# A change to a kernel

A Trainium2 kernel in raw Bass. Each change is traced through the code before it is run; then its result is given, and at the end why.

## The inputs

From the reference program:

~~~python
D_MODEL = 1024
BATCH = 1
SEQ = 4096
DEPTH = 1
DEC_BATCH = 8
DEC_SEQ = 16
PAST_LEN = 1024
CHUNK = 64
SSD_WIDTH = D_MODEL // 2
SSD_HEAD_DIM = 64
SSD_HEADS = SSD_WIDTH // SSD_HEAD_DIM
SSD_GROUPS = 2
SSD_HEADS_PER_GROUP = SSD_HEADS // SSD_GROUPS
SSD_STATE = 128
CONV_WIDTH = 4
CONV_DIM = SSD_WIDTH + 2 * SSD_GROUPS * SSD_STATE
GMLP_WIDTH = D_MODEL - SSD_WIDTH
GMLP_GROUPS = 8
GMLP_GROUP_DIM = GMLP_WIDTH // GMLP_GROUPS
GMLP_CHUNK = 128
IN_PROJ = SSD_WIDTH + CONV_DIM + SSD_HEADS + 2 * GMLP_WIDTH
N_EXPERT_GROUPS = 4
EXPERTS_PER_GROUP = 8
N_EXPERTS = N_EXPERT_GROUPS * EXPERTS_PER_GROUP
TOP_K_IN_GROUP = 2
D_EXPERT = 256
MOE_BLOCK = 128
EPS = 1e-6
kernel_name = "hybrid_ssd_gmlp_hmoe_stream_step"
~~~

The reference program's inputs, by name, type and shape:

~~~text
x_prompt: float32 [1, 4096, 1024]
x_sample: float32 [8, 16, 1024]
cache_conv: float32 [1, 8, 3, 1024]
state_ssm: float32 [1, 8, 8, 64, 128]
norm1_g: float32 [1, 1024]
w_in: float32 [1, 1024, 2568]
conv_w: float32 [1, 4, 1024]
conv_b: float32 [1, 1024]
dt_bias: float32 [1, 8]
a_log: float32 [1, 8]
d_skip: float32 [1, 8]
ssm_norm_g: float32 [1, 512]
ln_v_g: float32 [1, 512]
ln_v_b: float32 [1, 512]
w_spatial: float32 [1, 8, 128, 128]
b_spatial: float32 [1, 8, 128]
w_out: float32 [1, 1024, 1024]
norm2_g: float32 [1, 1024]
w_router_group: float32 [1, 1024, 4]
b_router_group: float32 [1, 4]
w_router_expert: float32 [1, 1024, 32]
b_router_expert: float32 [1, 32]
w_gate: float32 [1, 32, 1024, 256]
w_up: float32 [1, 32, 1024, 256]
w_down: float32 [1, 32, 256, 1024]
final_norm_g: float32 [1024]
~~~

## The kernel

This version passes the check below. Parts that the changes do not touch are left out, as marked.

~~~python
from contextlib import ExitStack
import concourse.bass as bass
from concourse import mybir
F32 = mybir.dt.float32
I32 = mybir.dt.int32
U32 = mybir.dt.uint32
ALU = mybir.AluOpType
ACT = mybir.ActivationFunctionType
AX = mybir.AxisListType
P = 128
D = 1024
KD = D // P
SEQ = 4096
NP = SEQ // P
NT = NP + 1
T = NT * P
SB, SL = 8, 16
H, HD = 8, 64
G, N = 2, 128
W = H * HD
CD = W + 2 * G * N
CB = CD // P
CW = 4
INP = W + CD + H + 2 * W
COL_Z, COL_X, COL_DT, COL_GU, COL_GV = 0, W, W + CD, W + CD + H, W + CD + H + W
# ... lines 26 to 31 left out
R_SG = R_BSP + H
R_BSS = R_SG + W // P
NROW = R_BSS + H
# ... lines 35 to 52 left out
        self.before, self.per_turn = self.base + self.n, per_turn
# ... lines 54 to 58 left out
def after(eng, sem, n):
    if isinstance(n, int) and n <= 0:
        return
    eng.wait_ge(sem, n)
DVE_TURN, POOL_TURN = 102, 32
def build(nc, x_prompt, x_sample, cache_conv, state_ssm, norm1_g, w_in, conv_w, conv_b, dt_bias, a_log,
# ... lines 65 to 68 left out
    with ctx:
# ... lines 70 to 80 left out
        arena = sb("arena", [P, ARENA])
# ... lines 82 to 84 left out
        tri = sb("tri", [P, P])
        stri = sb("stri", [P, P])
        tri_s = sb("tri_s", [P, P])
# ... lines 88 to 97 left out
        small_b = sb("small_b", [P, 3 * H])
        dtb_b, alog_b, dsk_b = (small_b[:, k * H:(k + 1) * H] for k in range(3))
        aneg_b = sb("aneg_b", [P, H])
        rb_b = sb("rb_b", [P, NR])
        wr_sb = sb("wr_sb", [P, KD, NR])
        wsT = sb("wsT", [P, H, P])
# ... lines 104 to 115 left out
        zz = [sb("zz", [P, W])] * 2
        gv = sb("gv", [P, W])
        dec = sb("dec", [P, H, P])
# ... lines 119 to 126 left out
        h2 = sb("h2", [P, D])
        rows = h2[0:NROW, 0:P]
        iota_i = ycat[:, 0:NR + 1 + NBLK].bitcast(I32)
        dt_t = sb("dt_t", [P, H])
        adt = sb("adt", [P, H])
        dtw = sb("dtw", [P, 8, H])
        e_in = sb("e_in", [P, 3 * H])
        e_out = sb("e_out", [P, 3 * H])
# ... lines 135 to 149 left out
        picks = sb("picks", [P, NT, 6])
        pend_i = sb("pend_i", [P, NE], I32)
        tab = sb("tab", [P, 3, NBLK], I32)
        rowpos = sb("rowpos", [P, NT, 2], I32)
# ... lines 154 to 157 left out
        PB = [ps(f"PB{u}", [P, 512]) for u in range(2)]
# ... lines 159 to 161 left out
        MB = ps("MB", [P, 512])
        dt_p, acs_p, tot_p = MB[:, 0:H], MB[:, H:2 * H], MB[:, 2 * H:3 * H]
# ... lines 164 to 166 left out
        names = """started consts w_scaled eout_a cols_full cols_out ws_full ws_out states_zero
            xsq_ready xr_ready x_scaled xT_full xT_out
            proj0 proj1 proj_gv proj_gu proj_z xbc0_out xbc1_out gv_out gu_out z_out
            xbcT_full xbcT_out halo_saved conv_done zs_ready xc_ready cb_done xb_full xb_out
            dt_done dt_read lg_read cb_read rank_read dtneg_ready dtexp_ready dtrec_ready dt_ready trid_ready acs_done bcast_done
            ein_ready eout_ready seg_done decay_ready dec_ready xw_ready
            mixed_done bn_ready vr_ready v_ready ycat_hi
            ydiag_done yoff_done states_done state_ready gated_ready ysq_ready yr_ready ycat_ready
            ycT_full ycT_out out0 out1 x2_half x2_ready x2sq_ready x2r_ready h2_ready
            h2T_full h2T_out logits_done gexin_ready gexout_ready pick_ready rank_done slots_ready
            smp_zero smp_cache_T smp_cache_out smp_ws_T smp_ws_out smp_st_T smp_st_out smp_masks smp_dec_full
            smp_dec_out smp_new stateT_full stateT_out
# ... lines 179 to 188 left out
        smp_cache_loaded, smp_st_loaded, smp_ws_loaded = sem("smp_cache_loaded"), sem("smp_st_loaded"), sem("smp_ws_loaded")
# ... lines 190 to 203 left out
        def at_tile(tiles, t):
            if isinstance(t, int):
                return tiles[t, :, :]
            return tiles[bass.ds(t, 1), :, :].rearrange("a p d -> (a p) d")
        def input_tile(t):
            if isinstance(t, int) and t == NP:
# ... lines 210 to 221 left out
        wsT_s = take(H * P).rearrange("p (h t) -> p h t", h=H)
        ws_nat = take(H * P).rearrange("p (h t) -> p h t", h=H)
# ... lines 224 to 234 left out
        pickk = take(2 * NT).rearrange("p (t a) -> p t a", a=2)
        pos_t = take(2 * NT * NE).rearrange("p (t e) -> p t e", e=NE)
# ... lines 237 to 245 left out
        class Turn:
            def __init__(self, j, u):
                self.j, self.u = j, u
                self.i = 2 * j + u
                n = self.i if isinstance(self.i, int) else None
                self.first, self.sample, self.end = n == 0, n == NP, n == NT
                self.prev = not self.first
                self.next, self.next2, self.next3 = (n is None or n + k <= NP for k in (1, 2, 3))
        def over_tiles(eng, turn, steps=None, per_turn=0):
            turn(Turn(0, 0))
            turn(Turn(0, 1))
            last = NP // 2 - 2
# ... lines 258 to 266 left out
            for i in range(2 * last, NT + 1):
                turn(Turn(i // 2, i % 2))
        def transpose8(pe, src, waits, done):
            for b in range(2):
                for sm, n in waits(b):
                    after(pe, s[sm], n)
                for k in range(4):
                    mm = nc.tensor.transpose(TB[b][:, k, :], src(4 * b + k), ident[:])
                mm.then_inc(s[done], 1)
        def block_of(t):
            return lambda c: t[:, c * P:(c + 1) * P]
        def project(pe, u, out, col, n, done, waits):
            for sm, v in waits:
                pe.wait_ge(s[sm], v)
            for k in range(KD):
                mm = nc.tensor.matmul(out, hT[u][:, k, :], w_in_sb[:, k, col:col + n], start=k == 0, stop=k == KD - 1)
            mm.then_inc(s[done], 1)
        def pe_turn(pe, tn):
# ... lines 285 to 289 left out
            if tn.sample:
                pe_sample_setup(pe)
            before = (lambda b: [("xT_out", 3 + b)]) if tn.first else \
                (lambda b: [("smp_st_out", SB - 1 + b)]) if tn.sample else (lambda b: [("ycT_out", 2 * i - 1 + b)])
            transpose8(pe, block_of(xbc), lambda b: [(f"xbc{b}_out", i + 1)] + before(b), "xbcT_full")
            cum, tot = (tri_s, blk_s) if tn.sample else (tri, ones)
            pe.wait_ge(s["dt_ready"], i + 1)
            pe.wait_ge(s["dt_read"], i + 1)
            nc.tensor.matmul(acs_p, cum[:], adt[:], start=True, stop=True)
            nc.tensor.matmul(tot_p, tot[:], adt[:], start=True, stop=True).then_inc(s["acs_done"], 1)
            pe.wait_ge(s["trid_ready"], i + 1)
            pe.wait_ge(s["state_ready"], i + 1)
            if tn.sample:
                pe.wait_ge(s["smp_cache_out"], 2)
            for b in range(2):
                mm = nc.tensor.matmul(SS[:, b, :], tot[:], flat(dec[:, half(b), :]), start=True, stop=True)
            mm.then_inc(s["bcast_done"], 1)
            if tn.next:
# ... lines 308 to 317 stand in the diff
            for b in range(2):
                pe.wait_ge(*((s["xbcT_out"], 1 + b) if tn.first else (s["h2T_out"], 2 * i - 1 + b)))
                for k in range(4 - 2 * b):
                    mm = nc.tensor.transpose(TB[b][:, k, :], xc[:, 4 * b + k, :], ident[:])
                mm.then_inc(s["xb_full"], 1)
            if tn.next:
# ... lines 324 to 330 stand in the diff
                pe.wait_ge(s["ws_out"], 2)
            ws = wsT_s if tn.sample else wsT
            for h in range(H):
                c = slice(h * HD, (h + 1) * HD)
                mm = nc.tensor.matmul(PB[0][:, c], ws[:, h, :], gv[:, c], start=True, stop=True)
# ... lines 336 to 338 left out
            after(pe, s["gated_ready"], i)
            for h in range(H):
                c = slice(h * HD, (h + 1) * HD)
                mm = nc.tensor.matmul(YB[:, c], dec[:, h, :], xdt[:, c], start=True, stop=True)
            mm.then_inc(s["ydiag_done"], 1)
            if tn.sample:
                pe_sample_states(pe)
            else:
                for g in range(G):
                    c = slice(g * 256, (g + 1) * 256)
                    mm = nc.tensor.matmul(SS[:, 0, c], xc[:, 6 + g, :], state[:, c], start=True, stop=True)
                mm.then_inc(s["yoff_done"], 1)
                for g in range(G):
                    c = slice(g * 256, (g + 1) * 256)
                    mm = nc.tensor.matmul(SS[:, 1, c], btok[:, g * N:(g + 1) * N], xw[:, c], start=True, stop=True)
# ... lines 354 to 369 stand in the diff
            for b in range(2):
                if tn.next:
                    pe.wait_ge(s[("gu_out", "z_out")[b]], i + 2)
                else:
                    pe.wait_ge(*((s["ycat_hi"], i + 1) if b == 0 else (s["x2_half"], 2 * i)))
                for k in range(KD):
# ... lines 376 to 392 stand in the diff
            pe.wait_ge(smp_cache_loaded, 16)
            pe.wait_ge(s["state_ready"], NP + 1)
            R = SB * (CW - 1)
            for c in range(CB):
                mm = nc.tensor.transpose(SS[:, c // 4, (c % 4) * R:(c % 4 + 1) * R], cache_sb[0:R, c * P:(c + 1) * P],
# ... lines 398 to 400 left out
            transpose8(pe, lambda c: ws_nat[:, c, :], lambda b: [("ycT_out", 2 * NP - 1 + b)], "smp_ws_T")
# ... lines 402 to 407 left out
        def pe_sample_states(pe):
            pe.wait_ge(s["smp_masks"], 3)
            pe.wait_ge(s["smp_st_out"], SB)
            pe.wait_ge(s["seg_done"], NP + 1)
            for g in range(G):
                for q in range(SB):
# ... lines 414 to 420 stand in the diff
            for n in range(8):
                after(pe, s["smp_new"], n)
# ... lines 423 to 429 stand in the diff
                if k == 0:
                    mm.then_inc(s["dn_full"], 1)
            mm.then_inc(s["stateT_full"], 1)
        def pe_phase1(pe):
            pe.wait_ge(s["consts"], 1)
            pe.wait_ge(s["x_scaled"], 1)
            transpose8(pe, block_of(x_in[0]), lambda b: [], "xT_full")
# ... lines 437 to 444 left out
            transpose8(pe, block_of(x_in[1]), lambda b: [("xT_out", 1 + b)], "xT_full")
            pe.wait_ge(s["w_scaled"], 1)
            project(pe, 0, PB[0][:, :], COL_X, 512, "proj0", [("xT_out", 2)])
            project(pe, 0, PB[1][:, :], COL_X + 512, 512, "proj1", [])
            project(pe, 0, PB[0][:, :], COL_GU, 512, "proj_gu", [("xbc0_out", 1)])
            project(pe, 0, PB[1][:, :], COL_GV, 512, "proj_gv", [("xbc1_out", 1)])
            project(pe, 0, dt_p, COL_DT, H, "dt_done", [("cols_out", 1)])
            project(pe, 0, PB[1][:, :], COL_Z, 512, "proj_z", [("gv_out", 1)])
            pe.wait_ge(s["ws_out"], 2)
            over_tiles(pe, lambda tn: pe_turn(pe, tn))
        def act_turn(act, tn):
# ... lines 456 to 460 left out
            if tn.sample:
                act_sample_setup(act)
            for b in range(2):
                act.wait_ge(s["xbcT_full"], 2 * i + 1 + b)
                if tn.sample:
                    for k in range(4):
                        ins = nc.scalar.activation(xT_s[:, 4 * b + k, :, CW - 1:],
                                                   TB[b][:, k, :].rearrange("p (q l) -> p q l", q=SB), ACT.Copy)
                else:
                    act.wait_ge(s["halo_saved"], i + 1)
                    ins = nc.scalar.activation(xT[:, half(b), CW - 1:], TB[b][:, :, :], ACT.Copy)
                ins.then_inc(s["xbcT_out"], 1)
            act.wait_ge(s["z_out"], i + 1)
            nc.scalar.activation(zz[u][:, :], zz[u][:, :], ACT.Silu).then_inc(s["zs_ready"], 1)
            if tn.next:
                act.wait_ge(s["proj0"], i + 2)
                if isinstance(i, int) and i == NP - 1:
                    act.wait_ge(convp_stored, 16)
                nc.scalar.activation(xbc[:, 0:512], PB[0][:, :], ACT.Copy).then_inc(s["xbc0_out"], 1)
            act.wait_ge(s["conv_done"], i + 1)
            nc.scalar.activation(xc[:, :, :], xc[:, :, :], ACT.Silu).then_inc(s["xc_ready"], 1)
            act.wait_ge(s["ein_ready"], i + 1)
# ... lines 483 to 485 left out
            nc.scalar.activation(dec[:, :, :], dec[:, :, :], ACT.Exp).then_inc(s["decay_ready"], 1)
            if tn.prev:
                act_h2T(act, i)
            act.wait_ge(s["xb_full"], 2 * i + 1)
            after(act, s["gated_ready"], i)
            nc.scalar.activation(xtok[:, :], flat(TB[0][:, :, :]), ACT.Copy).then_inc(s["xb_out"], 1)
            act.wait_ge(s["xb_full"], 2 * i + 2)
            after(act, s["states_done"], i)
            nc.scalar.activation(btok[:, :], flat(TB[1][:, 0:2, :]), ACT.Copy).then_inc(s["xb_out"], 1)
            if tn.next:
                act.wait_ge(s["proj1"], i + 2)
                nc.scalar.activation(xbc[:, 512:], PB[1][:, :], ACT.Copy).then_inc(s["xbc1_out"], 1)
            if tn.prev:
# ... lines 499 to 502 left out
            if tn.sample:
                act.wait_ge(s["smp_dec_full"], 1)
                nc.scalar.activation(st_dec, sd_p, ACT.Exp).then_inc(s["smp_dec_out"], 1)
            act.wait_ge(s["gated_ready"], i + 1)
            for g in range(G):
                c = slice(g * 256, (g + 1) * 256)
                ins = nc.scalar.activation(tmp[:, c], yb[:, c], ACT.Square, accum_out=sq[:, 2 + g:3 + g])
            ins.then_inc(s["ysq_ready"], 1)
            if tn.next:
                act.wait_ge(s["proj_gv"], i + 2)
                act.wait_ge(s["mixed_done"], i + 1)
# ... lines 514 to 521 stand in the diff
                act.wait_ge(s["dtneg_ready"], i + 2)
                nc.scalar.activation(dtw[:, 2, :], dtw[:, 1, :], ACT.Exp).then_inc(s["dtexp_ready"], 1)
            for b in range(2):
# ... lines 525 to 530 stand in the diff
            nc.scalar.activation(h2[:, :], x_res[u][:, :], ACT.Square, accum_out=sq[:, 1:2]).then_inc(s["x2sq_ready"], 1)
        def act_xsq(act, j, u):
            act.wait_ge(x_loaded[u], 16 * (j + 1))
            nc.scalar.activation(flat(hT[u][:, :, :]), x_in[u][:, :], ACT.Square, accum_out=sq[:, 0:1]).then_inc(s["xsq_ready"], 1)
        def act_xT(act, t, u):
            for b in range(2):
                act.wait_ge(s["xT_full"], 2 * t + 1 + b)
                nc.scalar.activation(hT[u][:, half(b), :], TB[b][:, :, :], ACT.Copy).then_inc(s["xT_out"], 1)
        def act_h2T(act, i):
            for b in range(2):
                act.wait_ge(s["h2T_full"], 2 * i - 1 + b)
                nc.scalar.activation(tT[:, half(b), :], TB[b][:, :, :], ACT.Copy).then_inc(s["h2T_out"], 1)
        def act_sample_setup(act):
            R = SB * (CW - 1)
            act.wait_ge(s["smp_cache_T"], 1)
            for b in range(2):
                for k in range(4):
                    ins = nc.scalar.activation(xT_s[:, 4 * b + k, :, 0:CW - 1],
                                               SS[:, b, k * R:(k + 1) * R].rearrange("p (q l) -> p q l", q=SB), ACT.Copy)
                ins.then_inc(s["smp_cache_out"], 1)
            for q in range(SB):
                act.wait_ge(s["smp_st_T"], q + 1)
                nc.scalar.activation(st_T[:, q, :], flat(TB[q % 2][:, :, :]), ACT.Copy).then_inc(s["smp_st_out"], 1)
        def act_end(act):
            act_h2T(act, NT)
            act.wait_ge(s["gexin_ready"], NT)
            nc.scalar.activation(gexo[:, :], gex[:, :], ACT.Exp).then_inc(s["gexout_ready"], 1)
            act.wait_ge(s["stateT_full"], 1)
            nc.scalar.activation(tmp[:, :], YB[:, :], ACT.Copy).then_inc(s["stateT_out"], 1)
        def act_phase1(act):
# ... lines 561 to 568 left out
            nc.scalar.activation(xbc[:, 0:512], PB[0][:, :], ACT.Copy).then_inc(s["xbc0_out"], 1)
            act.wait_ge(s["proj1"], 1)
            nc.scalar.activation(xbc[:, 512:], PB[1][:, :], ACT.Copy).then_inc(s["xbc1_out"], 1)
            act.wait_ge(s["proj_gu"], 1)
            nc.scalar.activation(gu[0][:, :], PB[0][:, :], ACT.Gelu_apprx_tanh).then_inc(s["gu_out"], 1)
            act.wait_ge(s["proj_gv"], 1)
            nc.scalar.activation(gv[:, :], PB[1][:, :], ACT.Gelu_apprx_tanh).then_inc(s["gv_out"], 1)
            act.wait_ge(s["dtneg_ready"], 1)
            nc.scalar.activation(dtw[:, 2, :], dtw[:, 1, :], ACT.Exp).then_inc(s["dtexp_ready"], 1)
            act.wait_ge(s["proj_z"], 1)
            nc.scalar.activation(zz[0][:, :], PB[1][:, :], ACT.Copy).then_inc(s["z_out"], 1)
            over_tiles(act, lambda tn: act_turn(act, tn))
        V = nc.vector
        def per_head(ap):
            return ap.rearrange("p (h a) -> p h a", a=1).broadcast_to([P, H, HD])
        def heads(ap):
            return ap.rearrange("p (h d) -> p h d", h=H)
        def dve_turn(dve, st, tn):
            i, j, u = tn.i, tn.j, tn.u
            v = 1 - u
            if tn.end:
                dve_route(dve, st, NT)
                dve_slots(dve, st, NT)
                return
            if tn.sample:
                for b in range(2):
                    dve.wait_ge(s["smp_ws_T"], b + 1)
                    V.tensor_tensor(wsT_s[:, half(b), :], TB[b][:, :, :], over(tri_s, 4), ALU.mult).then_inc(s["smp_ws_out"], 1)
            dve.wait_ge(s["xbcT_out"], 2 * (i + 1))
            tap = cols[:, R_CW:R_CW + CW * CB].rearrange("p (w b) -> p w b", w=CW)
            for w in range(CW - 1, -1, -1):
                for c in range(CB):
                    if tn.sample:
# ... lines 602 to 612 left out
            V.tensor_copy(xT[:, :, 0:CW - 1], xT[:, :, P:]).then_inc(s["halo_saved"], 1)
            dve.wait_ge(s["acs_done"], i + 1)
            st.link(V.tensor_copy(e_in[:, 0:2 * H], MB[:, H:3 * H]))
            V.tensor_tensor(e_in[:, 2 * H:], e_in[:, H:2 * H], e_in[:, 0:H], ALU.subtract).then_inc(s["ein_ready"], 1)
            dve.wait_ge(s["bcast_done"], i + 1)
            for h in range(H):
# ... lines 619 to 626 stand in the diff
            dve.wait_ge(s["cb_read"], i + 1)
            dve.wait_ge(s["decay_ready"], i + 1)
            for g in range(G):
                ins = V.tensor_tensor(dec[:, half(g), :], dec[:, half(g), :],
                                      cbm[:, g:g + 1, :].broadcast_to([P, 4, P]), ALU.mult)
            ins.then_inc(s["dec_ready"], 1)
            dve.wait_ge(s["xb_out"], 2 * (i + 1))
            dve.wait_ge(s["eout_ready"], i + 1)
            st.link(V.tensor_tensor(heads(xdt[:, :]), heads(xtok[:, :]), per_head(dt_t[:, :]), ALU.mult))
            V.tensor_tensor(heads(xw[:, :]), heads(xdt[:, :]), per_head(e_out[:, 2 * H:]), ALU.mult).then_inc(s["xw_ready"], 1)
            st.inc(V.tensor_tensor(heads(yb[:, :]), heads(xtok[:, :]), per_head(dsk_b), ALU.mult))
# ... lines 638 to 644 stand in the diff
            b0 = R_BSS if tn.sample else R_BSP
            st.link(V.tensor_tensor(heads(tmp[:, :]), heads(PB[0][:, :]), per_head(cols[:, b0:b0 + H]), ALU.add))
            V.tensor_tensor(ycat[:, W:], tmp[:, :], gu[u][:, :], ALU.mult).then_inc(s["ycat_hi"], 1)
            dve.wait_ge(s["ydiag_done"], i + 1)
            dve.wait_ge(s["ycat_hi"], i + 1)
            st.inc(V.tensor_tensor(yb[:, :], yb[:, :], YB[:, :], ALU.add))
            dve.wait_ge(s["yoff_done"], i + 1)
            st.link(V.tensor_tensor(heads(tmp[:, :]), heads(SS[:, 0, :]), per_head(e_out[:, 0:H]), ALU.mult))
            st.link(V.tensor_tensor(yb[:, :], yb[:, :], tmp[:, :], ALU.add))
            dve.wait_ge(s["zs_ready"], i + 1)
            V.tensor_tensor(yb[:, :], yb[:, :], zz[u][:, :], ALU.mult).then_inc(s["gated_ready"], 1)
            if tn.sample:
                dve_sample_states(dve, st)
            else:
# ... lines 659 to 672 stand in the diff
                dve.wait_ge(s[f"out{b}"], i + 1)
                V.tensor_tensor(x_res[u][:, c], x_res[u][:, c], PB[b][:, :], ALU.add).then_inc(s["x2_half"], 1)
            dve.wait_ge(s["x2_half"], 2 * (i + 1))
            dve.wait_ge(s["x2r_ready"], i + 1)
            V.scalar_tensor_tensor(out=h2[:, :], in0=x_res[u][:, :], scalar=rs[:, 1:2], in1=g2_b[:, :],
                                   op0=ALU.mult, op1=ALU.mult).then_inc(s["h2_ready"], 1)
        def over(mask, n):
            return mask[:, :].rearrange("p (a t) -> p a t", a=1).broadcast_to([P, n, P])
# ... lines 681 to 683 left out
        def dve_v(dve, st, t):
            dve.wait_ge(s["gv_out"], t + 1)
            st.inc(V.bn_stats(bn6[:, :], gv[:, :]))
            st.wait()
            if not isinstance(t, int):
# ... lines 689 to 694 left out
        def dve_dt(dve, st, t):
            dve.wait_ge(s["dt_done"], t + 1)
            V.tensor_tensor(dtw[:, 0, :], dt_p, dtb_b, ALU.add).then_inc(s["dt_read"], 1)
            dve.wait_ge(s["dt_read"], t + 1)
            V.scalar_tensor_tensor(out=dtw[:, 1, :], in0=dtw[:, 0, :], scalar=-1.0, in1=dtw[:, 0, :],
                                   op0=ALU.mult, op1=ALU.min).then_inc(s["dtneg_ready"], 1)
            dve.wait_ge(s["dtexp_ready"], t + 1)
            st.link(V.tensor_scalar(dtw[:, 3, :], dtw[:, 2, :], 2.0, None, ALU.add))
            V.reciprocal(dtw[:, 4, :], dtw[:, 3, :]).then_inc(s["dtrec_ready"], 1)
# ... lines 704 to 709 left out
        def dve_route(dve, st, i):
            dve.wait_ge(s["logits_done"], i)
            V.tensor_tensor(lgs[:, :], lg_p, rb_b[:, :], ALU.add).then_inc(s["lg_read"], 1)
            dve.wait_ge(s["lg_read"], i)
            gbest, gkey, b1, k1, b2, k2 = (rt[:, c:c + 1] for c in range(6))
            gone = rt[:, 12:16]
            first_max(st, lgs[:, 0:NG], NG, iota_g[:, :], gbest, gkey, eqt[:, 0:NG], gone)
            st.inc(V.tensor_scalar(gex[:, 0:NG], lgs[:, 0:NG], gbest, None, ALU.subtract))
            st.link(V.tensor_scalar(gone, gone, -1.0, BIG, ALU.add, ALU.mult))
            st.link(V.tensor_tensor(em[:, :].rearrange("p (g e) -> p g e", g=NG), lgs[:, NG:].rearrange("p (g e) -> p g e", g=NG),
                                    gone.rearrange("p (g a) -> p g a", a=1).broadcast_to([P, NG, EG]), ALU.add))
            first_max(st, em[:, :], NE, iota_e[:, :], b1, k1, eqt[:, :], oh[:, 0, :])
            st.link(V.scalar_tensor_tensor(out=em[:, :], in0=oh[:, 0, :], scalar=-4.0 * BIG, in1=em[:, :], op0=ALU.mult, op1=ALU.add))
            first_max(st, em[:, :], NE, iota_e[:, :], b2, k2, eqt[:, :], oh[:, 1, :])
            V.tensor_tensor(gex[:, NG:], b2, b1, ALU.subtract).then_inc(s["gexin_ready"], 1)
            V.tensor_tensor(oh[:, 2, :], oh[:, 0, :], oh[:, 1, :], ALU.add).then_inc(s["pick_ready"], 1)
        def dve_slots(dve, st, i):
            k1, k2 = rt[:, 3:4], rt[:, 5:6]
            ssum, den, w1, w2, p1, p2 = (rt[:, c:c + 1] for c in range(6, 12))
            dve.wait_ge(s["gexout_ready"], i)
            st.link(V.tensor_reduce(ssum, gexo[:, 0:NG], AX.X, ALU.add))
            st.link(V.tensor_scalar(den, gexo[:, NG:], 1.0, ssum, ALU.add, ALU.mult))
            st.link(V.reciprocal(w1, den))
            st.inc(V.tensor_tensor(w2, w1, gexo[:, NG:], ALU.mult))
            dve.wait_ge(s["rank_done"], i)
            st.link(V.tensor_tensor(rk[:, :], rk_p, carry[:, :], ALU.add))
            V.tensor_tensor(carry[:, :], carry[:, :], cnt_p, ALU.add).then_inc(s["rank_read"], 1)
            for k, p in ((0, p1), (1, p2)):
                st.link(V.tensor_tensor(eqt[:, :], oh[:, k, :], rk[:, :], ALU.mult))
                st.link(V.tensor_reduce(p, eqt[:, :], AX.X, ALU.add))
            sl = rt[:, 0:3]
            st.inc(V.scalar_tensor_tensor(out=rt[:, 0:1], in0=k1, scalar=float(T), in1=p1, op0=ALU.mult, op1=ALU.add))
            st.link(V.scalar_tensor_tensor(out=rt[:, 1:2], in0=k2, scalar=float(T), in1=p2, op0=ALU.mult, op1=ALU.add))
            after(dve, scattered, 32 * (i - 1))
            st.inc(V.tensor_scalar(slots[:, 0:2], rt[:, 0:2], float(NE * T), None, ALU.add))
            st.inc(V.tensor_copy(slots[:, 2:3], tok_id[:, :]))
            pk = picks[:, bass.ds(i - 1, 1), :].rearrange("p a c -> p (a c)") if not isinstance(i, int) else picks[:, i - 1, :]
            st.inc(V.tensor_copy(pk[:, 0:1], k1))
            st.inc(V.tensor_copy(pk[:, 1:2], k2))
            st.inc(V.tensor_copy(pk[:, 2:4], rt[:, 10:12]))
            st.inc(V.tensor_copy(pk[:, 4:6], rt[:, 8:10]))
            st.wait()
            V.tensor_scalar(tok_id[:, :], tok_id[:, :], float(P), None, ALU.add).then_inc(s["slots_ready"], 1)
            dve.wait_ge(s["slots_ready"], i)
        def dve_sample_masks(dve, st):
            dve.wait_ge(s["smp_zero"], 2)
            dve.wait_ge(s["xc_ready"], NT)
# ... lines 757 to 760 left out
            for g in range(G):
                ins = V.tensor_tensor(bmask[:, g, :, :],
                                      btok[:, g * N:(g + 1) * N].rearrange("p (a n) -> p a n", a=1).broadcast_to([P, SB, N]),
                                      row_s[:, :].rearrange("p (q a) -> p q a", a=1).broadcast_to([P, SB, N]), ALU.mult)
            ins.then_inc(s["smp_masks"], 1)
            V.tensor_copy(heads(adt_e), per_head(adt[:, :])).then_inc(s["smp_masks"], 1)
        def dve_sample_states(dve, st):
            dve.wait_ge(s["smp_dec_out"], 1)
            for n in range(8):
                b, w = n // 2, n % 2
                o = st_old[:, half(w), b, :]
                d = st_dec[:, b * SB + 4 * w:b * SB + 4 * w + 4].rearrange("p (q a) -> p q a", a=1).broadcast_to([P, 4, N])
                dve.wait_ge(s["states_done"], NP + 1 + n)
                st.link(V.tensor_tensor(o, o, d, ALU.mult))
                V.tensor_tensor(o, o, SS[:, 1, :].rearrange("p (q n) -> p q n", q=4), ALU.add).then_inc(s["smp_new"], 1)
        def dve_phase1(dve):
# ... lines 777 to 787 left out
            for b in range(2):
                V.tensor_tensor(wsT[:, half(b), :], SS[:, b, :].rearrange("p (h t) -> p h t", h=4), over(tri, 4),
# ... lines 790 to 792 left out
                if k % 4 == 0:
                    dve.wait_ge(win_loaded[k // 4], 16)
                ins = V.tensor_scalar(w_in_sb[:, k, :], w_in_sb[:, k, :], cols[:, R_G1 + k:R_G1 + k + 1], None, ALU.mult)
            ins.then_inc(s["w_scaled"], 1)
            dve.wait_ge(wout_loaded, 16)
# ... lines 798 to 805 stand in the diff
            if not isinstance(n, int):
                nc.gpsimd.tensor_tensor(spare[:, k:k + 1], neg_half[:, 0:1], neg_half[:, 0:1], ALU.mult)
        def root(pool, st, out, in_, scale, n):
            st.link(nc.gpsimd.tensor_scalar(out, in_, scale, EPS, ALU.mult, ALU.add))
            return nc.gpsimd.tensor_tensor(out, out, neg_half[:, 0:n], ALU.pow)
        def pool_turn(pool, st, tn):
            i, j, u = tn.i, tn.j, tn.u
# ... lines 813 to 828 stand in the diff
                root(pool, st, rs[:, 0:1], sq[:, 0:1], 1.0 / D, 1).then_inc(s["xr_ready"], 1)
# ... lines 830 to 847 stand in the diff
            r, r2, a = dtw[:, 5, :], dtw[:, 6, :], dtw[:, 7, :]
            st.link(g.tensor_tensor(r, dtw[:, 2, :], dtw[:, 4, :], ALU.mult))
            st.link(g.tensor_tensor(r2, r, r, ALU.mult))
            st.link(g.tensor_scalar(a, r2, ARTANH[4], ARTANH[3], ALU.mult, ALU.add))
            for k in (2, 1, 0):
                st.link(g.tensor_tensor(a, a, r2, ALU.mult))
                st.link(g.tensor_scalar(a, a, ARTANH[k], None, ALU.add))
            st.inc(g.tensor_scalar(dtw[:, 3, :], dtw[:, 0, :], 0.0, None, ALU.max))
# ... lines 856 to 861 stand in the diff
            if isinstance(i, int) and i == 1:
                pool.wait_ge(slots_zeroed, 16 * 8)
            for k in range(2):
                nc.gpsimd.indirect_dma_start(out=slot_d[:, :], out_offset=bass.IndirectOffsetOnAxis(ap=slots[:, k:k + 1], axis=0),
                                             in_=slots[:, 2:3], in_offset=None).then_inc(scattered, 16)
        def pool_phase1(pool):
# ... lines 868 to 878 left out
            select(tri[:], ones[:], ALU.is_ge, 0.0, 0, [[1, P]], -1)
# ... lines 880 to 885 left out
            st.link(g.tensor_tensor(tri_s[:], tri[:], blk_s[:], ALU.mult))
# ... lines 887 to 891 left out
            st.inc(g.tensor_copy(iota_e[:], iota_i[:, NG:NR]))
            st.inc(g.tensor_copy(iota_b[:], iota_i[:, NR + 1:]))
            g.tensor_copy(tok_id[:], iota_i[:, NR:NR + 1]).then_inc(s["consts"], 1)
            for t in range(2):
                pool.wait_ge(s["xsq_ready"], t + 1)
# ... lines 897 to 903 stand in the diff
            i, j, u = tn.i, tn.j, tn.u
            v = 1 - u
            if tn.next3:
                sp.wait_ge(s["xT_full"], 2 * (i + 2))
                sp.dma_start(x_in[v][:, :], input_tile(i + 3)).then_inc(x_loaded[v], 16)
            if tn.prev:
                sp.wait_ge(s["h2_ready"], i)
                sp.dma_start(at_tile(x2_tiles, i - 1), x_res[v][:, :]).then_inc(x2_stored, 16)
                sp.dma_start(at_tile(h2_tiles, i - 1), h2[:, :]).then_inc(h2_stored, 16)
            if tn.next:
                after(sp, x2_stored, 16 * i)
                sp.dma_start(x_res[v][:, :], input_tile(i + 1)).then_inc(res_loaded[v], 16)
            if isinstance(i, int) and i == NP - 1:
                sp.wait_ge(s["xbc1_out"], NP)
                sp.dma_start(conv_prompt[0, 0, :, :], xbc[P - CW + 1:, :]).then_inc(convp_stored, 16)
                sp.wait_ge(s["dt_done"], NT)
                sp.dma_start(cache_sb[0:SB * (CW - 1), :], cache_conv.rearrange("a q l c -> (a q l) c")).then_inc(smp_cache_loaded, 16)
                sp.dma_start(st_old, state_ssm.rearrange("a q (b h) d n -> (h d) (a q) b n", b=4)).then_inc(smp_st_loaded, 16)
                sp.wait_ge(s["smp_zero"], 1)
                for q in range(SB):
                    c = slice(q * SL, (q + 1) * SL)
                    sp.dma_start(ws_nat[c, :, c], w_spatial[0, :, 0:SL, 0:SL].rearrange("h t s -> t h s")).then_inc(smp_ws_loaded, 16)
            if tn.sample:
                sp.wait_ge(s["xbc1_out"], NT)
                for k in range(CW - 1):
                    sp.dma_start(conv_sample[0, :, k, :], xbc[SL - CW + 1 + k::SL, :]).then_inc(convs_stored, 16)
                sp.wait_ge(s["v_ready"], NT)
# ... lines 931 to 937 left out
        def sp_phase1(sp):
# ... lines 939 to 951 left out
            for k, w in enumerate((dt_bias, a_log, d_skip)):
                row(small_b[:, k * H:(k + 1) * H], w.broadcast_to([P, H]))
            row(rb_b[:, 0:NG], b_rg.broadcast_to([P, NG]))
            row(rb_b[:, NG:], b_re.broadcast_to([P, NE]))
            row(g2_b[:, :], norm2_g.broadcast_to([P, D]))
            row(lng_b[:, :], ln_v_g.broadcast_to([P, W]))
            row(lnb_b[:, :], ln_v_b.broadcast_to([P, W]))
# ... lines 959 to 986 left out
        def dve_tables(dve, st):
# ... lines 988 to 995 left out
            def over_b(x):
                return x.rearrange("p (a e) -> p a e", a=1).broadcast_to(shape)
            def over_e(x):
                return x.rearrange("p (b a) -> p b a", a=1).broadcast_to(shape)
# ... lines 1000 to 1014 left out
            shape2 = [P, 2 * NT, NE]
            def over_t(x):
                return x.rearrange("p (a e) -> p a e", a=1).broadcast_to(shape2)
            pk = flat(pickk[:, :, :])
            st.link(V.tensor_copy(pickk[:, :, :], picks[:, :, 0:2]))
            st.link(V.tensor_tensor(pos_t, over_t(iota_e[:, :]), pk.rearrange("p (t a) -> p t a", a=1).broadcast_to(shape2), ALU.is_equal))
# ... lines 1021 to 1024 left out
        def sp_phase2(sp):
            def load(e, slot):
# ... lines 1027 to 1029 left out
                def of(x):
                    return x[0, e, :, :] if isinstance(e, int) else x[0, bass.ds(e, 1), :, :].rearrange("a k n -> (a k) n")
# ... lines 1032 to 1047 left out
        def pool_phase2(pool):
            pool.wait_ge(scattered, 32 * NT)
            pool.wait_ge(h2_stored, 16 * NT)
# ... lines 1051 to 1054 left out
            def turn(j, u, last):
# ... lines 1056 to 1059 left out
                after(pool, s["gx_T"], 2 * (b - 1))
                after(pool, s["fenced"], b)
# ... lines 1062 to 1067 left out
        def pe_rows(pe, u, j):
            b = 2 * j + u
            pe.wait_ge(gathered[u], 16 * (j + 1))
            for k in range(2):
                after(pe, s[f"gx_out{k}"], b)
# ... lines 1073 to 1076 left out
        def pe_gate_up(pe, u, j):
# ... lines 1078 to 1083 left out
            after(pe, s["hb_ready"], b - 1)
            for k in range(KD):
                mm = nc.tensor.matmul(PB[u][:, :], hT[u][:, k, :], arena[:, bass.ds(slot + k * 2 * DE, 2 * DE)],
                                      start=k == 0, stop=k == KD - 1)
            mm.then_inc(s["gu_full"], 1)
        def pe_phase2(pe):
            pe.wait_ge(s["tables"], 1)
            pe.wait_ge(s["stateT_out"], 1)
            pe.wait_ge(s["h2T_out"], 2 * NT)
            pe.wait_ge(s["h2_ready"], NT)
            pe.wait_ge(s["smp_new"], 8)
            def turn(j, u, last):
# ... lines 1096 to 1101 left out
                after(pe, s["hbT_out"], b)
# ... lines 1103 to 1107 left out
                for n in range(2):
                    after(pe, s[f"dn_out{n}"], b)
# ... lines 1110 to 1117 left out
        def act_phase2(act):
            act.wait_ge(x2_stored, 16 * NT)
            def rows0(b, u):
                act.wait_ge(s["gx_T"], 2 * b + 1)
                after(act, s["gu_full"], b - 1)
                nc.scalar.activation(hT[u][:, half(0), :], TB[0][:, :, :], ACT.Copy).then_inc(s["gx_out0"], 1)
            def turn(j, u, last):
# ... lines 1125 to 1128 left out
                after(act, s["hb_ready"], b - 1)
                nc.scalar.activation(silu_g[u], PB[u][:, 0:DE], ACT.Silu).then_inc(s["silu_out"], 1)
                act.wait_ge(s["hbT_full"], b + 1)
                after(act, s["dn_full"], b + 1)
                nc.scalar.activation(hTb, YBv, ACT.Copy).then_inc(s["hbT_out"], 1)
                act.wait_ge(s["dn_full"], b + 2)
                after(act, ys_stored[u], 16 * j)
                nc.scalar.activation(x_res[u][:, 0:512], SS[:, 0, :], ACT.Copy).then_inc(s["dn_out0"], 1)
# ... lines 1137 to 1141 left out
        def dve_phase2(dve):
            def rows1(b, u):
                dve.wait_ge(s["gx_T"], 2 * b + 2)
                after(dve, s["gu_full"], b - 1)
                V.tensor_copy(hT[u][:, half(1), :], TB[1][:, :, :]).then_inc(s["gx_out1"], 1)
            def turn(j, u, last):
# ... lines 1148 to 1151 left out
                after(dve, s["hbT_full"], b - 1)
                V.tensor_tensor(hb2[u], silu_g[u], PB[u][:, DE:], ALU.mult).then_inc(s["hb_ready"], 1)
                dve.wait_ge(s["dn_full"], b + 2)
                after(dve, ys_stored[u], 16 * j)
                V.tensor_copy(x_res[u][:, 512:], SS[:, 1, :]).then_inc(s["dn_out1"], 1)
            dve.wait_ge(x2_stored, 16 * NT)
            rows1(0, 0)
            over_blocks(dve, turn)
        def over_out(eng, turn):
            turn(0, 0)
            turn(0, 1)
            with eng.Fori(1, NP // 2) as j:
                turn(j, 0)
                turn(j, 1)
            turn(NP // 2, 0)
        def sp_phase3(sp):
            sp.wait_ge(s["dn_full"], NBLK + 1)
            sp.dma_start(gf_b, final_norm_g.rearrange("(a n) -> a n", a=1).broadcast_to([P, D])).then_inc(gf_loaded, 16)
# ... lines 1170 to 1172 left out
            def turn(j, u):
                t = 2 * j + u
                sp.wait_ge(s["fin_out"], t + 1)
                known = isinstance(t, int)
                out = y_sample.rearrange("b l d -> (b l) d") if known and t == NP else at_tile(y_tiles, t)
                sp.dma_start(out, fin_o[u]).then_inc(fy_stored[u], 16)
                if not known or t + 2 <= NP:
# ... lines 1180 to 1182 left out
            with sp.Fori(1, NP // 2 - 1) as j:
                turn(j, 0)
                turn(j, 1)
            for t in range(NP - 2, NT):
                turn(t // 2, t % 2)
            for u in range(2):
                sp.wait_ge(fy_stored[u], 16 * (NP // 2 + 1 - u))
            for sm, n in ((convp_stored, 1), (convs_stored, CW - 1), (vs_stored, 1), (ssm_stored, 2), (x2_stored, NT), (h2_stored, NT)):
                sp.wait_ge(sm, 16 * n)
        def pool_phase3(pool, st):
            for u in range(2):
                pool.wait_ge(ys_stored[u], 16 * (NBLK // 2))
            def turn(j, u):
                t = 2 * j + u
                pool.wait_ge(s["fin_idx"], t + 1)
                after(pool, s["fin_out"], t - 1)
# ... lines 1199 to 1202 left out
                if isinstance(t, int) and t == 0:
# ... lines 1204 to 1212 left out
            pool_r(NP)
# ... lines 1214 to 1220 left out
        def dve_phase3(dve):
            def turn(j, u):
                t = 2 * j + u
                known = isinstance(t, int)
                dve.wait_ge(fx_loaded[u], 16 * (j + 1))
                dve.wait_ge(fy_gathered[u], 32 * (j + 1))
                if not known or t + 2 <= NP:
# ... lines 1228 to 1230 left out
                after(dve, s["fin_out"], t)
# ... lines 1232 to 1239 left out
                after(dve, fy_stored[u], 16 * j)
# ... lines 1241 to 1247 left out
            with dve.Fori(1, NP // 2 - 1) as j:
                turn(j, 0)
                turn(j, 1)
            for t in range(NP - 2, NT):
# ... lines 1252 to 1282 left out
_OUTS = [(1, SEQ, D), (SB, SL, D), (1, 1, CW - 1, CD), (1, 1, H, HD, N), (1, SB, CW - 1, CD), (1, SB, H, HD, N),
# ... lines 1284 to 1299 left out
~~~

## The check

Each version is built for the chip and then run in the instruction-level simulator with its race detector on. The run must end, and the outputs must be finite and agree with the reference within bounds. A version can fail by a data race, a semaphore race, a deadlock, NaN or inf, wrong values, a read of memory that it has not written, or a refusal by the build. The simulator fills memory that was never written with NaN and refuses most reads of bytes that still belong to an earlier tile.

## Change 1, to the kernel above

~~~diff
--- before.py
+++ after.py
@@ -308,10 +308,11 @@
                 project(pe, v, PB[0][:, :], COL_X, 512, "proj0",
                         [("xT_out", 2 * (i + 2)), ("gu_out", 1) if tn.first else ("x2_half", 2 * i - 1)])
             if tn.prev:
-                pe_router(pe, i, lambda b: [("xbcT_out", 2 * i + 1 + b)])
+                pe.wait_ge(s["h2_ready"], i)
+                transpose8(pe, block_of(h2), lambda b: [("xbcT_out", 2 * i + 1 + b)], "h2T_full")
             pe.wait_ge(s["xc_ready"], i + 1)
             after(pe, s["dec_ready"], i)
-            pe.wait_ge(*((s["ein_ready"], 1) if tn.first else (s["lg_read"], i)))
+            pe.wait_ge(s["ein_ready"], i + 1)
             for g in range(G):
                 mm = nc.tensor.matmul(cb_p[:, g * P:(g + 1) * P], xc[:, 4 + g, :], xc[:, 6 + g, :], start=True, stop=True)
             mm.then_inc(s["cb_done"], 1)
@@ -324,7 +325,7 @@
                 project(pe, v, PB[1][:, :], COL_X + 512, 512, "proj1",
                         [("z_out", 1) if tn.first else ("x2_half", 2 * i)])
             if tn.prev:
-                pe_rank(pe, i)
+                pe_router(pe, i)
             pe.wait_ge(s["v_ready"], i + 1)
             pe.wait_ge(*((s["xbc0_out"], i + 2) if tn.next else (s["x2_half"], 2 * i - 1)))
             if tn.first:
@@ -354,16 +355,19 @@
                 mm.then_inc(s["states_done"], 1)
             if tn.next:
                 project(pe, v, PB[1][:, :], COL_GV, 512, "proj_gv", [("xbc1_out", i + 2)])
+            if tn.prev:
+                pe_rank(pe, i, tn.sample)
+            if tn.next:
                 project(pe, v, PB[0][:, :], COL_GU, 512, "proj_gu", [("ycat_hi", i + 1)])
-                project(pe, v, PB[1][:, :], COL_Z, 512, "proj_z", [("gv_out", i + 2)])
+                project(pe, v, dt_p, COL_DT, H, "dt_done", [("cb_read", 1) if tn.first else ("rank_read", i)])
             if tn.next2:
                 pe.wait_ge(s["x_scaled"], i + 3)
                 transpose8(pe, block_of(x_in[u]), lambda b: [("xb_out", 2 * i + 1 + b)], "xT_full")
-            if tn.next:
-                project(pe, v, dt_p, COL_DT, H, "dt_done", [("cb_read", 1) if tn.first else ("rank_read", i)])
             pe.wait_ge(s["ycat_ready"], i + 1)
             transpose8(pe, block_of(ycat),
                        lambda b: [("xT_out", 2 * i + 5 + b) if tn.next2 else ("xb_out", 2 * i + 1 + b)], "ycT_full")
+            if tn.next:
+                project(pe, v, PB[1][:, :], COL_Z, 512, "proj_z", [("gv_out", i + 2)])
             pe.wait_ge(s["ycT_out"], 2 * (i + 1))
             if tn.first:
                 pe.wait_ge(s["w_scaled"], 2)
@@ -376,17 +380,16 @@
                     mm = nc.tensor.matmul(PB[b][:, :], tT[:, k, :], w_out_sb[:, k, b * 512:(b + 1) * 512],
                                           start=k == 0, stop=k == KD - 1)
                 mm.then_inc(s[f"out{b}"], 1)
-        def pe_router(pe, i, banks, banked=True):
-            pe.wait_ge(s["h2_ready"], i)
-            transpose8(pe, block_of(h2), banks, "h2T_full")
+        def pe_router(pe, i):
             pe.wait_ge(s["h2T_out"], 2 * i)
-            pe.wait_ge(*((s["ein_ready"], i + 1) if banked else (s["smp_dec_out"], 1)))
+            pe.wait_ge(*((s["rank_read"], NP) if isinstance(i, int) and i == NT else (s["cb_read"], i + 1)))
             for k in range(KD):
                 mm = nc.tensor.matmul(lg_p, tT[:, k, :], wr_sb[:, k, :], start=k == 0, stop=k == KD - 1)
             mm.then_inc(s["logits_done"], 1)
-        def pe_rank(pe, i):
+        def pe_rank(pe, i, after_decay=False):
             pe.wait_ge(s["pick_ready"], i)
-            pe.wait_ge(s["cb_read"], min(i + 1, NT) if isinstance(i, int) else i + 1)
+            if after_decay:
+                pe.wait_ge(s["smp_dec_out"], 1)
             nc.tensor.matmul(rk_p, stri[:], oh[:, 2, :], start=True, stop=True)
             nc.tensor.matmul(cnt_p, ones[:], oh[:, 2, :], start=True, stop=True).then_inc(s["rank_done"], 1)
         def pe_sample_setup(pe):
@@ -414,7 +417,7 @@
                     mm = nc.tensor.matmul(SS[:, 0, g * 256:(g + 1) * 256], cmask[:, g, q * P:(q + 1) * P],
                                           st_T[:, q, g * 256:(g + 1) * 256], start=q == 0, stop=q == SB - 1)
             mm.then_inc(s["yoff_done"], 1)
-            pe.wait_ge(s["rank_read"], NP)
+            pe.wait_ge(s["lg_read"], NP)
             for b in range(4):
                 mm = nc.tensor.matmul(sd_p[:, b * SB:(b + 1) * SB], adt_e[:, b * P:(b + 1) * P], row_s[:], start=True, stop=True)
             mm.then_inc(s["smp_dec_full"], 1)
@@ -423,7 +426,9 @@
                 nc.tensor.matmul(SS[:, 1, :], xw[:, (n // 2) * P:(n // 2 + 1) * P],
                                  flat(bmask[:, n // 4, half(n % 2), :]), start=True, stop=True).then_inc(s["states_done"], 1)
         def pe_end(pe, tn):
-            pe_router(pe, NT, lambda b: [("ycT_out", 2 * NT - 1 + b)], False)
+            pe.wait_ge(s["h2_ready"], NT)
+            transpose8(pe, block_of(h2), lambda b: [("ycT_out", 2 * NT - 1 + b)], "h2T_full")
+            pe_router(pe, NT)
             pe_rank(pe, NT)
             for k in range(4):
                 mm = nc.tensor.transpose(YB[:, k * P:(k + 1) * P], state[:, k * P:(k + 1) * P], ident[:])
@@ -514,8 +519,6 @@
                 nc.scalar.activation(gv[:, :], PB[1][:, :], ACT.Gelu_apprx_tanh).then_inc(s["gv_out"], 1)
                 act.wait_ge(s["proj_gu"], i + 2)
                 nc.scalar.activation(gu[v][:, :], PB[0][:, :], ACT.Gelu_apprx_tanh).then_inc(s["gu_out"], 1)
-                act.wait_ge(s["proj_z"], i + 2)
-                nc.scalar.activation(zz[v][:, :], PB[1][:, :], ACT.Copy).then_inc(s["z_out"], 1)
             if tn.next2:
                 act_xT(act, i + 2, u)
             if tn.next:
@@ -525,6 +528,9 @@
                 act.wait_ge(s["ycT_full"], 2 * i + 1 + b)
                 after(act, s["logits_done"], i)
                 nc.scalar.activation(tT[:, half(b), :], TB[b][:, :, :], ACT.Copy).then_inc(s["ycT_out"], 1)
+            if tn.next:
+                act.wait_ge(s["proj_z"], i + 2)
+                nc.scalar.activation(zz[v][:, :], PB[1][:, :], ACT.Copy).then_inc(s["z_out"], 1)
             act.wait_ge(s["x2_half"], 2 * (i + 1))
             after(act, h2_stored, 16 * i)
             after(act, s["h2T_full"], 2 * i)
@@ -619,8 +625,6 @@
                 a = e_in[:, h:h + 1]
                 ins = V.tensor_scalar(dec[:, h, :], SS[:, h // 4, (h % 4) * P:(h % 4 + 1) * P], a, a, ALU.min, ALU.subtract)
             ins.then_inc(s["seg_done"], 1)
-            if tn.prev:
-                dve_route(dve, st, i)
             dve.wait_ge(s["cb_done"], i + 1)
             V.tensor_tensor(cbm[:, :, :], cb_p.rearrange("p (g t) -> p g t", g=G),
                             over(tri_s if tn.sample else tri, G), ALU.mult).then_inc(s["cb_read"], 1)
@@ -638,7 +642,7 @@
             if tn.sample:
                 dve_sample_masks(dve, st)
             if tn.prev:
-                dve_slots(dve, st, i)
+                dve_route(dve, st, i)
             if tn.next2:
                 dve_scale_x(dve, i + 2, u)
             dve.wait_ge(s["mixed_done"], i + 1)
@@ -659,14 +663,16 @@
                 dve.wait_ge(s["states_done"], i + 1)
                 st.link(V.tensor_tensor(heads(state[:, :]), heads(state[:, :]), per_head(e_out[:, H:2 * H]), ALU.mult))
                 V.tensor_tensor(state[:, :], state[:, :], SS[:, 1, :], ALU.add).then_inc(s["state_ready"], 1)
+            if tn.prev:
+                dve_slots(dve, st, i)
             dve.wait_ge(s["yr_ready"], i + 1)
             for g in range(G):
                 c = slice(g * 256, (g + 1) * 256)
                 ins = V.tensor_scalar(ycat[:, c], yb[:, c], rs[:, 2 + g:3 + g], None, ALU.mult)
             ins.then_inc(s["ycat_ready"], 1)
             if tn.next:
+                dve_dt(dve, st, i + 1)
                 dve_v(dve, st, i + 1)
-                dve_dt(dve, st, i + 1)
             dve.wait_ge(res_loaded[u], 16 * (j + 1))
             for b in range(2):
                 c = slice(b * 512, (b + 1) * 512)
@@ -798,8 +804,8 @@
             for k in range(W // P):
                 ins = V.tensor_scalar(w_out_sb[:, k, :], w_out_sb[:, k, :], cols[:, R_SG + k:R_SG + k + 1], None, ALU.mult)
             ins.then_inc(s["w_scaled"], 1)
+            dve_dt(dve, st, 0)
             dve_v(dve, st, 0)
-            dve_dt(dve, st, 0)
             over_tiles(dve, lambda tn: dve_turn(dve, st, tn), st, DVE_TURN)
             return st
         def fence(n, k):
@@ -813,16 +819,9 @@
             if tn.end:
                 pool_scatter(pool, NT)
                 return
-            after(pool, s["ydiag_done"], i)
-            pool.wait_ge(s["dt_ready"], i + 1)
-            nc.gpsimd.tensor_tensor(dec[:, :, :], over(tri_s if tn.sample else tri, H),
-                                    adt[:, :].rearrange("p (h a) -> p h a", a=1).broadcast_to([P, H, P]),
-                                    ALU.mult).then_inc(s["trid_ready"], 1)
             if tn.sample:
                 pool.wait_ge(s["dt_done"], NT)
                 nc.gpsimd.memset(cmask[:, :, :], 0.0).then_inc(s["smp_zero"], 1)
-            if tn.prev:
-                pool_scatter(pool, i)
             if tn.next2:
                 pool.wait_ge(s["xsq_ready"], i + 3)
                 fence(i, 1)
@@ -830,18 +829,22 @@
             pool.wait_ge(s["ysq_ready"], i + 1)
             fence(i, 1)
             root(pool, st, rs[:, 2:4], sq[:, 2:4], 1.0 / 256, 2).then_inc(s["yr_ready"], 1)
+            if tn.prev:
+                pool_scatter(pool, i)
             if tn.next:
-                pool_v_dt(pool, st, i + 1)
+                pool_dt(pool, st, i + 1)
+                pool_v(pool, st, i + 1)
             if isinstance(i, int) and i == NP - 1:
                 pool.wait_ge(s["dt_done"], NT)
                 nc.gpsimd.memset(ws_nat[:, :, :], 0.0).then_inc(s["smp_zero"], 1)
             pool.wait_ge(s["x2sq_ready"], i + 1)
             fence(i, 1)
             root(pool, st, rs[:, 1:2], sq[:, 1:2], 1.0 / D, 1).then_inc(s["x2r_ready"], 1)
-        def pool_v_dt(pool, st, t):
+        def pool_v(pool, st, t):
             pool.wait_ge(s["bn_ready"], t + 1)
             fence(t, 1)
             root(pool, st, rs[:, 4:5], mv[:, 1:2], 1.0, 1).then_inc(s["vr_ready"], 1)
+        def pool_dt(pool, st, t):
             g = nc.gpsimd
             pool.wait_ge(s["dtrec_ready"], t + 1)
             after(pool, s["xw_ready"], t)
@@ -856,6 +859,11 @@
             st.link(g.tensor_tensor(a, a, r, ALU.mult))
             st.link(g.tensor_tensor(dt_t[:, :], a, dtw[:, 3, :], ALU.add))
             g.tensor_tensor(adt[:, :], dt_t[:, :], aneg_b[:, :], ALU.mult).then_inc(s["dt_ready"], 1)
+            pool.wait_ge(s["dt_ready"], t + 1)
+            after(pool, s["ydiag_done"], t)
+            mask = tri_s if isinstance(t, int) and t == NP else tri
+            g.tensor_tensor(dec[:, :, :], over(mask, H), adt[:, :].rearrange("p (h a) -> p h a", a=1).broadcast_to([P, H, P]),
+                            ALU.mult).then_inc(s["trid_ready"], 1)
         def pool_scatter(pool, i):
             pool.wait_ge(s["slots_ready"], i)
             fence(i, 2)
@@ -897,7 +905,8 @@
                 if t == 1:
                     pool.wait_ge(s["x_scaled"], 1)
                 root(pool, st, rs[:, 0:1], sq[:, 0:1], 1.0 / D, 1).then_inc(s["xr_ready"], 1)
-            pool_v_dt(pool, st, 0)
+            pool_dt(pool, st, 0)
+            pool_v(pool, st, 0)
             over_tiles(pool, lambda tn: pool_turn(pool, st, tn), st, POOL_TURN)
             return st
         def sp_turn(sp, tn):
~~~

### Trace

1. The hunks, in diff order.
- PE turn: `transpose8(h2)` stays before cb. `pe_router` loses its transpose. cb (MB-family PSUM) now waits `ein_ready`, i+1.
- PE: `pe_rank` is replaced by `pe_router` after proj1.
- PE: `pe_rank` goes after proj_gv. The dt projection moves up, before the x transposes. proj_z moves down, after the ycat transposes.
- `pe_router` now waits `cb_read` (or `rank_read` NP at the end); `pe_rank` drops `cb_read` and takes `smp_dec_out` for the sample tile.
- Sample states: `rank_read` NP becomes `lg_read` NP.
- `pe_end`: transpose inlined.
- ACT: the z copy (PB[1] to zz, `z_out`) moves after the tT copies.
- DVE: route moves after xw, slots after the state update; `dve_dt` precedes `dve_v`, also in phase 1.
- Pool: the dec mask product moves from the turn head into `pool_dt`; scatter moves after yr; `pool_v_dt` is split, dt first.

2. Is the small PSUM area still handed over in order? `MB` holds dt_p, acs_p and tot_p; where cb_p, lg_p, rk_p, cnt_p and sd_p lie is left out, so assume all share its bank. Middle turn i=5: acs waits `dt_read` 6; cb waits `ein_ready` 6, after DVE has read acs and tot; logits wait `cb_read` 6; rank waits `pick_ready` 5, which follows the DVE read that raises `lg_read` 5; dt waits `rank_read` 5. Every matmul follows the preceding read. At i=0 dt waits `cb_read` 1 instead. Ordered.

3. Sample turn, i=32, same bank: logits wait `cb_read` 33; sd waits `lg_read` 32; rank waits `smp_dec_out` 1 as well as `pick_ready` 32. At the end, logits wait `rank_read` 32 and rank waits `pick_ready` 33. The chain cb, lg, sd, rank, lg, rank stays closed.

4. Can the new orders form a cycle at i=5? DVE route waits `logits_done` 5; PE reaches the router after proj1 with `cb_read` 6, raised earlier on DVE, and `h2T_out` 10 from ACT, which needs only seg_done-era work. ACT's gex exponential needs `gexin_ready`, from that route. DVE slots wait `rank_done` 5; PE reaches rank after ydiag, yoff, states and proj_gv, and proj_gv needs `xbc1_out` 7, which ACT makes after proj1. DVE's state update precedes slots and needs states, which precede rank. No cycle there.

5. The tail of the turn: PE issues dt after `rank_read`, then needs `ycat_ready`, which DVE raises after slots and `yr_ready`. Pool makes yr before scatter, so scatter's wait on `slots_ready` does not block it. `dve_dt` waits `dtexp_ready`; ACT reaches that after gv, gu and the xT copies, none of which needs DVE past slots. ACT's z copy then follows the ycT copies, while PE issues proj_z before its wait on `ycT_out`. `out1` needs `z_out` i+2, available. No deadlock appears.

6. Is dec overwritten too early? `pool_dt` at t=6 waits `ydiag_done` 6, so the matmuls of tile 5 that read dec have completed. It waits `dt_ready` 7, raised by the Pool instruction that writes adt, so the cross-core hazard among Q7 cores that the Trainium skill describes is covered. Mask: t=32 comes from static turn 31, so `t == NP` selects `tri_s`; looped t stays below that. For t=0 `after` skips the wait and tri is already built.

7. tT and oh: the ycT copy keeps `after(act, s["logits_done"], i)`, so the later router still reads h2's transpose. oh is rewritten by route i+1, after DVE waited `rank_done` i. PB[1]: proj_gv, gv_out, proj_z, z_out, out1 is ordered. zz is one buffer; its new copy follows the wait on `gated_ready` i+1 on ACT. Clean.

8. Operation counts: route, slots, dt and v keep their instructions and the moved dec product has no `st` call, so `DVE_TURN` 102 and `POOL_TURN` 32 need no change.

9. What else relied on the old order of projections? In the old PE turn dt was the last user of `hT[v]` and `w_in_sb`: proj_gv, proj_gu, proj_z, x transposes, dt. Two printed consumers use `dt_done` NT as the sign that projections have ended: Pool, `pool.wait_ge(s["dt_done"], NT)` before `memset(ws_nat...)`, and SP, `sp.wait_ge(s["dt_done"], NT)` before loading `cache_sb` and `st_old`. Neither wait is changed.

10. Run turn i=31. PE now issues rank, proj_gu, then dt with `dt_done` reaching 33 = NT, then waits `ycat_ready` 32, does eight transposes, and only then proj_z, which reads `w_in_sb[:, k, 0:512]` for all eight k. TensorE completes matmuls in program order, so `dt_done` 33 covers earlier matmuls but not proj_z.

11. On SP, with `xbc1_out` 32 long met, `dt_done` 33 releases the loads of `cache_sb` (24 by 1024) and `st_old` (4096 fp32 per partition, 16 KiB) at once. SP waits neither `proj_z` nor `z_out` before them. DVE must still finish slots, ycat and more in step with PE, so the DMA can land while or before proj_z reads.

12. Do those bytes alias what proj_z reads? `wsT_s` and `ws_nat` come from `take(...)`; the definitions of `w_in_sb`, `take`, `st_old` and `cache_sb` are left out. The waits speak: the dt projection's inputs are `hT` and `w_in_sb`, and a cache or state load has no other printed reason to wait for the last projection. If the carved space reuses `w_in_sb`, its row for one k is 2568 × 4 = 10,272 bytes and the z columns are the first 2048 of each, so a contiguous 16 KiB `st_old` inside that area must touch a z part.

13. Other uses at the boundary: the ws_nat memset on Pool comes after `pool_v`, ordered after gv_out but not proj_z. The cmask memset in turn 32 follows turn 31's `x2sq_ready`, which needs `out1` and hence proj_z, so it is covered. `wsT_s` is written much later.

14. Weighing: bank hand-over, dec, oh, tT and the wait graph close. What remains is `dt_done` NT, which no longer means that `w_in_sb` is free, with SP's loads and Pool's memset unordered against proj_z in turn 31. The aliasing is inferred from the waits, not printed. The race detector is expected to report the sample-setup DMA writes against the z projection's reads before wrong values are compared.

Verdict before the run: it fails with a data race (chance of passing: 13 in 100).

### Result

The version failed with a data race.

~~~text
RaceCondition: Single-core race (core 0)
READ(arena) without proper synchronization with prior op WRITE(arena) that updates smp_cache_loaded to 16, but this READ only waited on smp_cache_loaded >= 0. The prior op is SDMA packets on HWDGE queue of SP (qSPDynamicHW) engines 0,1,2,3,4,5,6,7,8,9,10,11 (#164 on engine 0).
Prior Instruction I-6673 :  SP DMACopy wait:S[dt_done]>=33 out=[dt.float32@arena_set+15808:[[20544, 24], [1, 1024]]] in=[dt.float32@in_cache_conv_set:[[1024, 24], [1, 1024]]] queue=qSPDynamicHW mode=Copy oob_is_err=True cce_op=AluOpType.bypass single_packet=False ant_dge_precooked=True  update:S[smp_cache_loaded]+=16
Current Instruction I-1552 :  PE Matmult out=[dt.float32@PB1_set:[[512, 128], [1, 512]]] in=[dt.float32@arena_set+15408:[[20544, 128], [1, 512]], dt.float32@hT0_set+768:[[1024, 128], [1, 128]]] start_tensor_calc=False stop_tensor_calc=False tile_size=(128, 128) tile_position=(0, 0) 
~~~

## Trying a fix

Steps 9 to 13 found it. The PE read at `arena` 15408 is 6 × 2568, the k=6 z block of `proj_z`; SP's `cache_sb` write at 15808 overlaps its last 112 columns, released by `dt_done` 33. SP's loads need `proj_z` NT; Pool's `ws_nat` memset gets the same wait.

~~~diff
--- before.py
+++ after.py
@@ -836,5 +836,5 @@
                 pool_v(pool, st, i + 1)
             if isinstance(i, int) and i == NP - 1:
-                pool.wait_ge(s["dt_done"], NT)
+                pool.wait_ge(s["proj_z"], NT)
                 nc.gpsimd.memset(ws_nat[:, :, :], 0.0).then_inc(s["smp_zero"], 1)
             pool.wait_ge(s["x2sq_ready"], i + 1)
@@ -926,5 +926,5 @@
                 sp.wait_ge(s["xbc1_out"], NP)
                 sp.dma_start(conv_prompt[0, 0, :, :], xbc[P - CW + 1:, :]).then_inc(convp_stored, 16)
-                sp.wait_ge(s["dt_done"], NT)
+                sp.wait_ge(s["proj_z"], NT)
                 sp.dma_start(cache_sb[0:SB * (CW - 1), :], cache_conv.rearrange("a q l c -> (a q l) c")).then_inc(smp_cache_loaded, 16)
                 sp.dma_start(st_old, state_ssm.rearrange("a q (b h) d n -> (h d) (a q) b n", b=4)).then_inc(smp_st_loaded, 16)
~~~

`proj_z` reaches 33 in turn 31 on the last matmul that reads `w_in_sb`, so both writers follow every projection. PE needs `ycat_ready` 32 and `gv_out` 33 first, and neither depends on SP's new loads or Pool's memset, so no cycle appears. No operation count changes. The sample-turn `cmask` memset is already behind Pool's turn-31 wait. The remaining risk is a second race in the reordered turn that the first one hid. Chance of passing: 85 in 100.

The patched version passed the check.

The run confirms that no race or deadlock is left under the check; a chip was not tried. The patch cures the fault: the loads and the memset now wait through the ycat transposes and `proj_z`. Whether `st_old` and `ws_nat` were exposed rests on left-out definitions, and no run tested either hunk alone. Pool's `cmask` wait still names `dt_done`; the turn-31 wait already covers it, so renaming it would only keep the printed waits alike.

## Why change 1 failed

A write that reuses a buffer has to be ordered after the buffer's last reader, here by its own wait or by one that already covers it. In the kernel before the change dt was the last projection, and TensorE completes matmuls in program order, so `dt_done` NT covered every reader of `w_in_sb`; now `proj_z` NT does.

A chip would be exposed: the architecture page of the Trainium skill states that engines synchronize only through semaphores, so z could be computed from cache values.

The trace in hindsight. The trace's forecast was right. Steps 9 to 11 decided it.

Step 9 miscounts: "Two printed consumers use `dt_done` NT". Three printed waits do: two on Pool, one on SP.

Step 12 guessed the aliasing from the waits, as its definitions are left out; the message settles it for `cache_sb`, not for `st_old`. Step 13's `ws_nat` memset was never reported by a run; the patched version orders it behind `proj_z`. Step 4 leaned on left-out ACT lines, and the patched version's run shows no deadlock in this order.

To carry over. When a change reorders instructions on one engine, list every wait elsewhere that uses a moved instruction's semaphore as the sign that a buffer is free, and check that every access to the buffer is still ordered before what the wait releases, by that wait or by another.
